# A change to a kernel

A Trainium2 kernel in raw Bass. Each change is traced through the code before it is run; then its result is given, and at the end why.

## The inputs

From the reference program:

~~~python
D_MODEL = 1024
BATCH = 1
SEQ = 1024
DEPTH = 1
GRID_W = 64
CTX_LEN = 256
A_HEAD_DIM = 64
A_HEADS = D_MODEL // A_HEAD_DIM
A_WIDTH = A_HEADS * A_HEAD_DIM
A_DECAY_LORA = 64
A_ICLR_LORA = 64
A_CONV = 3
R_QK_DIM = 256
R_HEADS = D_MODEL // R_QK_DIM
R_V_DIM = 2 * R_QK_DIM
R_QK_WIDTH = R_HEADS * R_QK_DIM
R_V_WIDTH = R_HEADS * R_V_DIM
R_CHUNK = 128
ROPE_BASE = 10000.0
NORM_EPS = 1e-6
A_GN_EPS = 64e-5
R_GN_EPS = 1e-5
L2_EPS = 1e-12
IN_SIZES = (3 * A_WIDTH, A_WIDTH, 2 * A_DECAY_LORA, 2 * A_ICLR_LORA,
            R_QK_WIDTH, R_QK_WIDTH, R_V_WIDTH, R_V_WIDTH, D_MODEL, D_MODEL)
N_IN = sum(IN_SIZES)
_first_inputs = first_inputs
_narrow_inputs = first_inputs
MIX_WIDTH = D_MODEL
ATTN_HEADS = 4
QK_HEAD_DIM = 64
V_HEAD_DIM = 2 * QK_HEAD_DIM
ATTN_WIDTH = ATTN_HEADS * V_HEAD_DIM
QK_WIDTH = ATTN_HEADS * 2 * QK_HEAD_DIM
ROT_DIM = QK_HEAD_DIM // 4
ROPE_THETA = 500000.0
QBLOCK = 128
RNN_WIDTH = MIX_WIDTH - ATTN_WIDTH
RNN_HEADS = 8
RNN_CONV_WIDTH = 4
def setup_inputs(seed=0):
    out = dict(first_inputs(seed))
    for name, value in second_inputs(seed + 1).items():
        if name != "x":
            out[name + "_2"] = value
    return out
def setup_inputs(seed=0):
    import zlib
    import numpy as np
    out = dict(_drawn_inputs(seed))
    spreads = {}
    factors = {}
    for name, (base, spread) in spreads.items():
        noise = np.random.default_rng([zlib.crc32(name.encode()), seed]).standard_normal(out[name].shape)
        drawn = base * np.exp(spread * noise) if base else spread * noise
        out[name] = jnp.asarray(drawn.astype(out[name].dtype))
    for name, factor in factors.items():
        out[name] = (out[name] * factor).astype(out[name].dtype)
    return out
~~~

## The kernel

This version passes the check below. Parts that the changes do not touch are left out, as marked.

~~~python
from contextlib import ExitStack
import numpy as np
import concourse.bass as bass
from concourse import mybir
F32 = mybir.dt.float32
F32R = mybir.dt.float32r
I32 = mybir.dt.int32
ALU = mybir.AluOpType
ACT = mybir.ActivationFunctionType
AX = mybir.AxisListType
P = 128
D = 1024
T = 1024
TC = 256
TA = T + TC
KT = D // P
CH = 256
EPS = 1e-6
HALF = 512
# ... lines 20 to 27 left out
COL = {}
_n = 0
for _name, _w in PARAMS:
    COL[_name] = _n
    _n += _w
N_PAR = _n
NBUF = 2
class Steps:
    def __init__(self, eng, sem, it=0, per=0, base=0):
        self.eng, self.sem, self.it, self.per, self.base, self.n = eng, sem, it, per, base, 0
    def done(self, ins):
        self.n += 1
        ins.then_inc(self.sem, 1)
        return ins
    def wait(self, back=0):
        self.eng.wait_ge(self.sem, self.it * self.per + (self.base + self.n - back))
# ... lines 44 to 51 left out
class Ring:
    def __init__(self, nc, ctx):
        self.nc, self.uses = nc, 0
        sem = lambda n: ctx.enter_context(nc.semaphore(n))
        self.full = [sem(f"w_full{b}") for b in range(NBUF)]
        self.free, self.cut, self.begun = sem("w_free"), sem("w_cut"), sem("w_begun")
        self.hi_done, self.held = sem("w_hi"), sem("w_held")
        self.base = 0
        self.split_base = 0
    def place(self, ctx, split=False):
        self.uses += 1
        self.buf = ctx.enter_context(self.nc.sbuf_tensor(f"w_ring{self.uses}", [P, NBUF, KT, CH], F32))
        if split:
            self.hl = ctx.enter_context(self.nc.sbuf_tensor(f"w_split{self.uses}", [P, NBUF, 2, KT, CH], F32R))
    def load(self, eng, src, i, per, l, split=False):
        if split:
            eng.wait_ge(self.cut, i * per + (self.split_base + l + 1))
        else:
            eng.wait_ge(self.free, i * per + (self.base - self.split_base + l + 1))
        b = (self.base + l) % NBUF
        eng.dma_start(self.buf[:, b], src).then_inc(self.full[b], 16)
    def landed(self, eng, i, per, l):
# ... lines 74 to 88 stand in the diff
        raw = self.buf[:, base % NBUF]
        if scalar:
            self.landed(eng, 0, 0, 0)
            self.nc.scalar.activation(hi, raw, ACT.Copy).then_inc(self.hi_done, 1)
        else:
            eng.wait_ge(self.hi_done, n + 1)
            self.nc.vector.tensor_tensor(lo, raw, hi.bitcast(F32), ALU.subtract).then_inc(self.cut, 1)
    def split_ready(self, pe, i, per, l):
        n = self.split_base + l
        pe.wait_ge(self.cut, i * per + (n + 1 + NBUF))
        return self.hl[:, n % NBUF, 0], self.hl[:, n % NBUF, 1]
    def end(self, chunks, split=False):
        self.base += chunks
        self.split_base += chunks if split else 0
def product3(nc, dst, a, b, start, stop, first=None):
    mm = nc.tensor.matmul(dst, a[0], b[0], start=start, stop=False)
    if first is not None:
# ... lines 106 to 137 stand in the diff
                nc.gpsimd.memset(ones[:], 1.0).then_inc(ones_set, 1)
            @block.scalar
# ... lines 140 to 163 stand in the diff
                for k in range(KT):
# ... lines 165 to 187 stand in the diff
                nc.vector.memset(eps[:, 0:1], EPS).then_inc(eps_set, 1)
                dve.wait_ge(tanh_ready, 1)
                s.done(nc.vector.tensor_scalar(gate[:], gate[:], 0.5, 0.5, ALU.mult, ALU.add))
# ... lines 191 to 222 stand in the diff
def tiles_of(i):
    c = 1 + 3 * (i // 2)
    return {"k": 2 * c + i % 2, "v": 2 * c + 2 + i % 2, "r": 2 * c + 4 + i % 2}
def project(nc, G, ring, uhl, w_in, w_rv, w_lora, proj, v_tok, X):
    COLS = [(0, HALF), (HALF, HALF), (2 * HALF, TC)]
    NB, NS = 6, 4
    NF, NV = N_PROJ // 2, RV // CH
    TT = TA // P
    only_x = {3 * g + 3 for g in range(4)} | set(range(17, NF))
    jobs = [(l, m, *COLS[c]) for l in range(NF) for m in range(2) for c in range(2 if l in only_x else 3)]
    jobs += [(NF + l, t, 0, CH) for l in range(NV) for t in range(TT)]
    NJ = len(jobs)
    first = {}
    for j in reversed(range(NJ)):
        first[jobs[j][0]] = j
# ... lines 238 to 246 left out
    who = [jobs[j][1] if kinds[j] == "lora" else 1 if kinds[j] in ("sigmoid", "silu") else j % 2 for j in range(NJ)]
    nth = [sum(who[a] == who[j] for a in range(j + 1)) for j in range(NJ)]
# ... lines 249 to 255 stand in the diff
        at += len(SLOTS[part])
    assert at < NJ
    AT = {j: [] for j in range(NJ + 1)}
    for n, (i, part) in enumerate(UNITS):
# ... lines 260 to 262 left out
    with ExitStack() as ctx:
        sb = lambda n, s: ctx.enter_context(nc.sbuf_tensor("pr_" + n, s, F32))
        sem = lambda n: ctx.enter_context(nc.semaphore("pr_" + n))
        par, epsv, cst = G["par"], G["eps"], G["cst"]
        K = lambda n: cst[:, CST[n] * P:(CST[n] + 1) * P]
# ... lines 268 to 274 stand in the diff
        AR = [sb(f"AR{x}", [P, 4, 2, P]) for x in range(2)]
# ... lines 276 to 278 left out
        by = lambda t: t.rearrange("p (a b) -> p a b", b=P)
        made, begun, tanh = sem("made"), ring.begun, sem("tanh")
        taken = [sem("taken_act"), sem("taken_dve")]
        stored = [sem(f"stored{b}") for b in range(NS)]
        raw_in, wl_in, padded, der_ready = [sem(f"raw_in{b}") for b in range(3)], sem("wl_in"), sem("padded"), sem("der_ready")
# ... lines 284 to 301 left out
        with nc.Block() as block:
            @block.sync
            def _(sp):
                def load(l):
                    ring.load(sp, w_in[l] if l < NF else w_rv[l - NF], 0, 0, l, split=True)
# ... lines 307 to 347 left out
                def store_bon(n):
                    i, part = UNITS[n]
# ... lines 350 to 357 stand in the diff
                    if j and kinds[j - 1] != "lora":
# ... lines 359 to 373 left out
                for b in range(NS):
                    sp.wait_ge(stored[b], stores(b, NJ))
# ... lines 376 to 379 left out
            @block.gpsimd
# ... lines 381 to 388 stand in the diff
                def dense(j):
                    l, m, c, w = jobs[j]
# ... lines 391 to 440 left out
            def _(act):
# ... lines 442 to 500 left out
                def powers(n, x):
# ... lines 502 to 509 left out
                    did("act", A(AR[x][:, 0:nt, 0], eA[0], ACT.Exp, scale=eA[1]), n, f"eA{x}")
                    if part < 2:
                        did("act", A(AR[x][:, 0:nt, 1], eR[0], ACT.Exp, scale=eR[1]), n, f"eR{x}")
# ... lines 513 to 522 stand in the diff
            def _(dve):
                V = nc.vector
                def take(j):
# ... lines 526 to 530 left out
                    if kinds[j] == "lora":
                        V.tensor_copy(lo[:, 1, c:c + w], src).then_inc(taken[1], 1)
# ... lines 533 to 582 left out
                def portion(n, p):
# ... lines 584 to 621 left out
                            did("dve", V.scalar_tensor_tensor(bon[:], bon[:], PC("r_k", i), r_[:], ALU.mult, ALU.mult), n, "bon")
# ... lines 623 to 629 stand in the diff
                V.memset(half[:], -W_DECAY / 2).then_inc(der_ready, 1)
                V.tensor_copy(by(chunk[:]), rep(K("chunk"), 4)).then_inc(der_ready, 1)
                for y, q in ((0, "w0"), (1, "a0")):
                    V.tensor_scalar(der[:, y], par[:, COL[q]:COL[q] + 16], 0.5, None, ALU.mult).then_inc(der_ready, 1)
                V.tensor_scalar(der[:, 2, 0:8], par[:, COL["k_a"]:COL["k_a"] + 8], 0.5, None, ALU.mult).then_inc(der_ready, 1)
                V.tensor_scalar(der[:, 2, 8:16], par[:, COL["k_a"]:COL["k_a"] + 8], -0.5, 1.0, ALU.mult, ALU.add).then_inc(der_ready, 1)
                V.tensor_scalar(der[:, 3, 0:8], par[:, COL["k_a"]:COL["k_a"] + 8], -1.0, 2.0, ALU.mult, ALU.add).then_inc(der_ready, 1)
# ... lines 637 to 642 stand in the diff
class Marks:
    def __init__(self, nc, ctx, name, names):
        self.sem = ctx.enter_context(nc.semaphore(name)) if ctx is not None else nc.alloc_semaphore(name)
# ... lines 646 to 653 left out
    def done(self, ins, name):
        assert self.names[self.n % len(self.names)] == name, (self.names[self.n % len(self.names)], name)
        self.n += 1
        ins.then_inc(self.sem, 1)
    def wait(self, eng, i, name):
        eng.wait_ge(self.sem, i * len(self.names) + self.at[name])
CST = {n: k for k, n in enumerate(
    ["ident", "ident64", "heads64", "after", "from", "before", "upto", "chunk", "rot", "ahead", "behind", "up", "down",
     "row", "rest"] + [f"lev{m}" for m in range(7)])}
def constants():
    p, f = np.arange(P)[:, None], np.arange(P)[None, :]
    t = {"ident": p == f, "ident64": p % 64 == f % 64, "heads64": p // 64 == f // 64,
         "after": f > p, "from": f >= p, "before": f < p, "upto": f <= p,
         "chunk": (f > 0) & (p >= 0),
         "rot": (p == f + 64) * -1.0 + (f == p + 64) * 1.0,
         "ahead": np.maximum(f - p, 0), "behind": np.maximum(p - f, 0),
         "up": f + 1 + 0 * p, "down": P - f + 0 * p, "row": p + 0 * f, "rest": P - 1 - p + 0 * f}
    for m in range(7):
        t[f"lev{m}"] = 1.0 * (p == f) - 1.0 * ((p >> (m + 1) == f >> (m + 1)) & (p >> m != f >> m))
    return np.concatenate([t[n] for n in CST], axis=1).astype(np.float32)
# ... lines 674 to 679 left out
def rwkv(nc, G, proj, Xd, oa):
    with nc.cleanup_on_exit(), ExitStack() as ctx:
        sb = lambda n, s, d=F32: ctx.enter_context(nc.sbuf_tensor("b_" + n, s, d))
        sem = lambda n: nc.alloc_semaphore("b_" + n)
        cst, par = G["cst"], G["par"]
# ... lines 685 to 714 left out
        ps = ctx.enter_context(nc.psum_tensor("b_ps", [P, 8, HALF], F32))
# ... lines 716 to 742 left out
        data_in, fin_in, stored = [sem("data_in0"), sem("data_in1")], sem("fin_in"), sem("stored")
        set_up, s_zero = sem("set_up"), [sem("s_zero_fwd"), sem("s_zero_bwd")]
        UNITS_B = [(i, n) for i in range(HP) for n in range(5)]
        before = lambda i, n: (i, n - 1) if n else (i - 1, 4)
        after = lambda i, n: ((i, n + 1) if n < 4 else (i + 1, 0)) if (i, n) != UNITS_B[-1] else None
# ... lines 748 to 753 left out
                def load(i):
                    b = i % 2
                    if i >= 2:
                        for x in range(2):
                            B[x]["dve"].wait(sp, i - 2, "4.QT")
                    for x in range(2):
                        sp.dma_start(AR[b][x][:], Xd["AR"][i, x, :, 0:8]).then_inc(data_in[b], 16)
                        sp.dma_start(AC[b][x][:], Xd["AR"][i, x, :, 8:10, 0]).then_inc(data_in[b], 16)
                        sp.dma_start(Bt[b][x][:], Xd["B"][i, x]).then_inc(data_in[b], 16)
                        sp.dma_start(Kt[b][x][:], Xd["K"][i, x]).then_inc(data_in[b], 16)
                    sp.dma_start(Vv[b][:], Xd["V"][i]).then_inc(data_in[b], 16)
# ... lines 765 to 1081 left out
                V.tensor_copy(ident_r[:], K("ident")).then_inc(set_up, 1)
                for x in range(2):
                    V.tensor_copy(tri[x][0][:], rep(K("ident"), 4)).then_inc(set_up, 1)
                    V.tensor_copy(tri[x][1][:], rep(K("ident"), 4)).then_inc(set_up, 1)
# ... lines 1086 to 1101 left out
                    dve_t.done(V.tensor_tensor(t, t, osq[:], ALU.mult), "on")
# ... lines 1103 to 1185 left out
def rope_2d():
    half = 64
    freqs = np.float32(10000.0) ** (-np.arange(half, dtype=np.float32) / np.float32(half))
    out = np.zeros((P, 2, 2, T), np.float32)
    for a, pos in enumerate((np.repeat(np.arange(T // 64), 64), np.tile(np.arange(64), T // 64))):
        ang = freqs[:, None] * pos[None, :].astype(np.float32)
        out[:, 0, a] = np.tile(np.cos(ang), (2, 1))
        out[:, 1, a] = np.tile(np.sin(ang), (2, 1))
    return out
def retention(nc, G, proj, v_tok, rope, orr):
    with ExitStack() as ctx:
        sb = lambda n, s: ctx.enter_context(nc.sbuf_tensor("c_" + n, s, F32))
        sem = lambda n: ctx.enter_context(nc.semaphore("c_" + n))
        cst, par, epsv = G["cst"], G["par"], G["eps"]
# ... lines 1200 to 1210 left out
        on = sb("on", [P, 4, HALF])
# ... lines 1212 to 1216 left out
        ps = ctx.enter_context(nc.psum_tensor("c_ps", [P, 8, HALF], F32))
# ... lines 1218 to 1236 left out
        qk_in, v_in, gr_in, cs_in, stored = sem("qk_in"), sem("v_in"), sem("gr_in"), sem("cs_in"), sem("stored")
# ... lines 1238 to 1361 left out
                                    mm = nc.tensor.transpose(ps[:, 6 + f % 2, tt * P:(tt + 1) * P], on[:, tt, f * P:(f + 1) * P], K("ident"))
# ... lines 1363 to 1435 left out
def columns_out(nc, pe, ring, chunks, rhl, ps, made, bank_free, first=0):
    for c in range(first, first + chunks):
        hi, lo = ring.split_ready(pe, 0, 0, c)
# ... lines 1439 to 1447 left out
        self.nc, self.base = nc, 0
# ... lines 1449 to 1451 left out
    def lo(self, dve, hl, k, src, n=None):
        dve.wait_ge(self.hi_ready, self.base + (k if n is None else n) + 1)
        self.nc.vector.tensor_tensor(hl[1][:, k], src, hl[0][:, k].bitcast(F32), ALU.subtract).then_inc(self.lo_ready, 1)
    def wait(self, eng, tiles):
        eng.wait_ge(self.lo_ready, self.base + tiles)
# ... lines 1457 to 1459 left out
        self.src, self.w, self.dst, self.how, self.scale = src, w, dst, how, scale
# ... lines 1461 to 1466 left out
def accumulate(nc, G, ring, name, parts, init=None, out_dram=None):
    with ExitStack() as ctx:
        sem = lambda n: ctx.enter_context(nc.semaphore(f"{name}_{n}"))
        NP_ = len(parts)
        raw = ctx.enter_context(nc.sbuf_tensor(f"{name}_raw", [P, 2, T], F32))
        a = [[ctx.enter_context(nc.sbuf_tensor(f"{name}_{n}{b}", [P, HK, T], F32R)) for n in ("hi", "lo")] for b in range(2)]
# ... lines 1473 to 1482 left out
            stored = sem("stored")
        ps = ctx.enter_context(nc.psum_tensor(f"{name}_ps", [P, 8, HALF], F32))
        cut = G["cut"]
        ring.place(ctx, split=True)
        with nc.Block() as block:
            @block.sync
            def _(sp):
                ring.load(sp, parts[0].w[0], 0, 0, 0, split=True)
                for p, part in enumerate(parts):
                    if not part.on_chip:
                        for k in range(HK):
                            n = HK * p + k
                            if n >= 2:
                                cut.wait(sp, n - 1)
                            sp.dma_start(raw[:, n % 2], part.src[k]).then_inc(raw_in[n % 2], 16)
                            if p == 0 and k == 2:
                                ring.load(sp, part.w[1], 0, 0, 1, split=True)
                    if p or part.on_chip:
                        for g in range(p == 0, 2):
                            ring.load(sp, part.w[g], 0, 0, 2 * p + g, split=True)
                    if p == 0 and init is not None:
# ... lines 1504 to 1511 stand in the diff
                        pool.dma_start(out_dram[m], parts[-1].dst[:, m]).then_inc(stored, 16)
                    pool.wait_ge(stored, 16 * KT)
# ... lines 1514 to 1521 left out
            def _(act):
                def hi(p, k):
# ... lines 1524 to 1533 left out
                for k in range(HK):
                    hi(0, k)
                    if k == 1:
# ... lines 1537 to 1542 stand in the diff
                            gate_in(KT * gates.index(p) + m + 2)
            @block.tensor
            def _(pe):
                for p in range(NP_):
                    hl = a[p % 2]
# ... lines 1548 to 1563 left out
            def _(dve):
# ... lines 1565 to 1575 left out
                for p, part in enumerate(parts):
                    for m in range(KT):
# ... lines 1578 to 1591 left out
                        if p in gates:
# ... lines 1593 to 1596 left out
                            if part.into is not None:
                                s.done(ins)
# ... lines 1599 to 1604 stand in the diff
                if gates:
                    dve.wait_ge(gated, KT * len(gates))
        cut.base += HK * NP_
        ring.end(2 * NP_, split=True)
class NormSems:
    def __init__(self, nc, ctx):
        sem = lambda m: ctx.enter_context(nc.semaphore(f"norm_{m}"))
        self.sq, self.summed, self.root, self.scaled, self.done, self.stored = (
            sem(m) for m in ("sq", "summed", "root", "scaled", "done", "stored"))
        self.base = {"k": 0, "r": 0, "scaled": 0, "stored": 0}
def rms(nc, G, name, src, dst, w_col, n=KT, per_tile=False, out_dram=None, factor=None, src_dram=None, hl=None):
    with ExitStack() as ctx:
        N = G["norm"]
        sq = ctx.enter_context(nc.sbuf_tensor(f"{name}_sq", [P, 2, T], F32))
        rstd = ctx.enter_context(nc.sbuf_tensor(f"{name}_rstd", [P, 2 if per_tile else 1, T], F32))
        ps = ctx.enter_context(nc.psum_tensor(f"{name}_ps", [P, 4, HALF], F32))
        src_in = ctx.enter_context(nc.semaphore(f"{name}_in")) if src_dram is not None else None
        cut = G["cut"]
# ... lines 1623 to 1658 left out
                        mm = nc.tensor.matmul(ps[:, 2 * (r % 2) + h], G["ones"][:], sq[:, k % 2, h * HALF:(h + 1) * HALF],
                                              start=per_tile or k == 0, stop=per_tile or k == n - 1)
# ... lines 1661 to 1674 left out
                        V.scalar_tensor_tensor(dst[:, k], src[:, k], G["par"][:, col:col + 1], rstd[:, r % 2],
                                               ALU.mult, ALU.mult).then_inc(N.done, 1)
# ... lines 1677 to 1713 left out
def project_2(nc, G, ring, hl, w, w_v, qk, v, xr, gr):
    with ExitStack() as ctx:
        sem = lambda n: ctx.enter_context(nc.semaphore(f"p2_{n}"))
        ps = ctx.enter_context(nc.psum_tensor("p2_ps", [P, 8, HALF], F32))
        made, taken = sem("made"), [sem("taken_act"), sem("taken_dve")]
        padded = sem("padded")
        ring.place(ctx, split=True)
# ... lines 1721 to 1726 stand in the diff
                return v[:, (j - 32) % 8, (j - 32) // 8 * CH:(j - 32) // 8 * CH + CH]
            if t < 8:
                return qk[:, t, cols]
            if t < 12:
                return xr[:, t - 8, LRU_PAD + cols.start:LRU_PAD + cols.stop]
            return gr[:, t - 12, cols]
        with nc.Block() as block:
            @block.sync
            def _(sp):
                for n in range(10):
                    ring.load(sp, w[n] if n < 8 else w_v[n - 8], 0, 0, n, split=True)
# ... lines 1738 to 1745 stand in the diff
                def bank_free(j):
# ... lines 1747 to 1749 left out
                for c in range(2):
                    hi, lo = ring.split_ready(pe, 0, 0, 8 + c)
# ... lines 1752 to 1760 left out
            def _(act):
                ring.split_first(act, True)
                for j in range(48):
# ... lines 1764 to 1769 stand in the diff
                ring.split_first(dve, False)
                for j in range(48):
# ... lines 1772 to 1777 stand in the diff
    with ExitStack() as ctx:
        sem = lambda m: ctx.enter_context(nc.semaphore(f"hr_{m}"))
        sb = lambda n, s: ctx.enter_context(nc.sbuf_tensor("hr_" + n, s, F32))
        sq, rstd, cs, tmp = sb("sq", [P, 2, T]), sb("rstd", [P, 2, T]), sb("cs", [P, 2, T]), sb("tmp", [P, T])
        ps = ctx.enter_context(nc.psum_tensor("hr_ps", [P, 8, HALF], F32))
        K = lambda n: G["cst"][:, CST[n] * P:(CST[n] + 1) * P]
        sq_ready, summed, root, rec, normed, turned, step, cs_in, tmp_ready, done = (
            sem(m) for m in ("sq", "summed", "root", "rec", "normed", "turned", "step", "cs", "tmp", "done"))
# ... lines 1786 to 1839 left out
                    V.scalar_tensor_tensor(qk[:, k], qk[:, k], G["par"][:, col:col + 1], rstd[:, k % 2],
                                           ALU.mult, ALU.mult).then_inc(normed, 1)
# ... lines 1842 to 1849 left out
        sem = lambda m: ctx.enter_context(nc.semaphore(f"at_{m}"))
        sb = lambda n, s: ctx.enter_context(nc.sbuf_tensor("at_" + n, s, F32))
# ... lines 1852 to 1855 left out
        ps = ctx.enter_context(nc.psum_tensor("at_ps", [P, 8, HALF], F32))
# ... lines 1857 to 1935 left out
                s.done(V.tensor_tensor(lp[:], G["par"][:, c0:c0 + 4:2], G["par"][:, c0 + 1:c0 + 4:2], ALU.mult))
# ... lines 1937 to 1950 left out
                    s.done(V.tensor_scalar(dg[:, b], K("ident"), rc[:, b, 0:1], None, ALU.mult))
# ... lines 1952 to 1969 left out
        sem = lambda m: ctx.enter_context(nc.semaphore(f"lr_{m}"))
        sb = lambda n, s: ctx.enter_context(nc.sbuf_tensor("lr_" + n, s, F32))
# ... lines 1972 to 1974 left out
        sp_ = sb("sp", [P, 3, RT])
        ps = ctx.enter_context(nc.psum_tensor("lr_ps", [P, 4, HALF], F32))
        par = G["par"]
        w_in, e_ready, l_ready, hb_ready, step, conv, gates, th_a, th_x, la, ex, tn, dn, root, done = (
            sem(m) for m in ("w", "e", "l", "hb", "step", "conv", "gates", "th_a", "th_x", "la", "ex", "tn", "dn", "root", "done"))
# ... lines 1980 to 2071 left out
FT = 24
PADF = 2
def up(nc, G, ring, hl, w_up, ff):
    with ExitStack() as ctx:
        sem = lambda m: ctx.enter_context(nc.semaphore(f"up_{m}"))
        raw = ctx.enter_context(nc.sbuf_tensor("up_raw", [P, 2, PADF + T], F32))
        gc = ctx.enter_context(nc.sbuf_tensor("up_gc", [P, 2, T], F32))
        vc = ctx.enter_context(nc.sbuf_tensor("up_vc", [P, 2, T], F32))
        ps = ctx.enter_context(nc.psum_tensor("up_ps", [P, 8, HALF], F32))
        made, taken, padded, step, convolved, gelu, done = (
            sem(m) for m in ("made", "taken", "padded", "step", "convolved", "gelu", "done"))
        stored = [sem("stored0"), sem("stored1")]
        ring.place(ctx, split=True)
        par = G["par"]
        R, UP = FT // 4, 4
# ... lines 2087 to 2104 stand in the diff
                            n = 2 * l + m
                            rows = slice(m * P, (m + 1) * P)
                            pe.wait_ge(taken, i * (2 * UP) + (n + 1))
                            for c in range(2):
                                cols = slice(c * HALF, (c + 1) * HALF)
                                for k in range(KT):
                                    mm = product3(nc, ps[:, (2 * n + c) % 8], (hi[:, k, rows], lo[:, k, rows]),
                                                  (hl[0][:, k, cols], hl[1][:, k, cols]), k == 0, k == KT - 1,
                                                  ring.begun if m == 0 and c == 0 and k == 0 else None)
                            mm.then_inc(made, 1)
# ... lines 2115 to 2122 stand in the diff
                            act.wait_ge(made, i * (2 * UP) + (n + 1))
# ... lines 2124 to 2148 stand in the diff
                            s.wait()
# ... lines 2150 to 2155 stand in the diff
        ring.end(FT, split=True)
SCRATCH = "Internal"
def build(nc, din, out):
    with ExitStack() as ctx:
        sb = lambda n, s: ctx.enter_context(nc.sbuf_tensor(n, s, F32))
        G = {"par": sb("par", [P, N_PAR]), "ones": sb("ones", [P, P]), "mod": sb("mod", [P, 24, 2]),
             "eps": sb("eps", [P, 8]), "cst": sb("cst", [P, len(CST) * P]), "par_dram": din["par"], "cst_dram": din["cst"]}
        dram = lambda n, s: nc.dram_tensor(n, s, F32, kind=SCRATCH).ap()
# ... lines 2164 to 2166 left out
        ff = dram("ff", [FT, P, T])
# ... lines 2168 to 2170 left out
        ring = Ring(nc, ctx)
        G["held"] = ring.held
# ... lines 2173 to 2182 stand in the diff
        PROJ = lambda t0: [proj[t0 + m, :, 0:T] for m in range(KT)]
        with ExitStack() as c1:
# ... lines 2185 to 2188 left out
            accumulate(nc, G, ring, "ra", parts_of(merged, din["w_out"], other, "scale", on_chip=True,
                                                   scale=lambda m: G["mod"][:, 16 + m, 0:1]),
# ... lines 2191 to 2233 left out
def layouts(z):
# ... lines 2235 to 2237 left out
    def chunks(w, ch=CH):
        k, m = w.shape
        return np.ascontiguousarray(w.reshape(k // P, P, m // ch, ch).transpose(2, 1, 0, 3))
# ... lines 2241 to 2269 left out
    return {
        "a_w_out": parts(z["a_w_out"]), "r_w_out": parts(z["r_w_out"]),
        "w_out": parts(z["w_out"]), "w_in_2": chunks(np.concatenate([w2[:, :1024], w2[:, 1536:]], axis=1)),
        "w_v_2": chunks(w2[:, 1024:1536]), "cst2": constants_2(), "rope1": rope_partial(),
# ... lines 2274 to 2280 stand in the diff
def kernel(**inputs):
# ... lines 2282 to 2285 left out
    din = {n: nc.dram_tensor(f"in_{n}", a.shape, mybir.dt.from_np(a.dtype), kind="ExternalInput").ap()
# ... lines 2287 to 2292 left out
~~~

## The check

Each version is built for the chip and then run in the instruction-level simulator with its race detector on. The run must end, and the outputs must be finite and agree with the reference within bounds. A version can fail by a data race, a semaphore race, a deadlock, NaN or inf, wrong values, a read of memory that it has not written, or a refusal by the build. The simulator fills memory that was never written with NaN and refuses most reads of bytes that still belong to an earlier tile.

## Change 1, to the kernel above

~~~diff
--- before.py
+++ after.py
@@ -74,15 +74,16 @@
         n = self.base + l
         eng.wait_ge(self.full[n % NBUF], i * (16 * per // NBUF) + 16 * (n // NBUF + 1))
         return self.buf[:, n % NBUF]
-    def split(self, pool, i, per, l):
+    def split_hi(self, act, l):
         n = self.split_base + l
-        raw = self.landed(pool, i, per, l)
-        pool.wait_ge(self.begun, i * per + (n + 1))
+        raw = self.landed(act, 0, 0, l)
+        act.wait_ge(self.begun, n + 1)
+        self.nc.scalar.activation(self.hl[:, n % NBUF, 0], raw, ACT.Copy).then_inc(self.hi_done, 1)
+    def split_lo(self, dve, l):
+        n = self.split_base + l
         hi, lo = self.hl[:, n % NBUF, 0], self.hl[:, n % NBUF, 1]
-        pool.nop().then_inc(self.held, 1)
-        self.nc.gpsimd.tensor_scalar(hi, raw, 1.0, None, ALU.mult).then_inc(self.hi_done, 1)
-        pool.wait_ge(self.hi_done, i * per + (n + 1))
-        self.nc.gpsimd.tensor_tensor(lo, raw, hi.bitcast(F32), ALU.subtract).then_inc(self.cut, 1)
+        dve.wait_ge(self.hi_done, n + 1)
+        self.nc.vector.tensor_tensor(lo, self.buf[:, (self.base + l) % NBUF], hi.bitcast(F32), ALU.subtract).then_inc(self.cut, 1)
     def split_first(self, eng, scalar):
         n, base = self.split_base, self.base
         hi, lo = self.hl[:, n % NBUF, 0], self.hl[:, n % NBUF, 1]
@@ -106,32 +107,43 @@
         mm.then_inc(first, 1)
     nc.tensor.matmul(dst, a[0], b[1], start=False, stop=False)
     return nc.tensor.matmul(dst, a[1], b[0], start=False, stop=stop)
-def norm_inputs(nc, G, ring, xT, ada_w, u, uhl):
-    NC = 3 * D // CH
+NA = 4
+def norm_inputs(nc, G, ring, xT, ada_w, w_first, u, uhl):
+    MS, MT = 16, 24
     with ExitStack() as ctx:
         sb = lambda n, s: ctx.enter_context(nc.sbuf_tensor(n, s, F32))
         sem = lambda n: ctx.enter_context(nc.semaphore(n))
         par, ones, mod, eps = G["par"], G["ones"], G["mod"], G["eps"]
         cond = sb("cond", [P, KT, 2])
         gate = sb("cond_gate", [P, 2, KT])
-        sq = sb("sq", [P, 2, TA])
-        rstd = sb("rstd", [P, TA])
-        row = sb("ada_row", [2, 3 * D])
-        ps = ctx.enter_context(nc.psum_tensor("ps_norm", [P, 6, HALF], F32))
-        row_ready = sem("row_ready")
-        x_in, par_in, cst_in, ones_set, eps_set = sem("x_in"), sem("par_in"), sem("cst_in"), sem("ones_set"), sem("eps_set")
+        sq = sb("sq", [P, TA])
+        rstd = sq
+        aw = sb("ada", [P, NA, KT, P])
+        ps = ctx.enter_context(nc.psum_tensor("ps_norm", [P, 4, HALF], F32))
+        x_in = [sem(f"x_in{b}") for b in range(2)]
+        ada_in = [sem(f"ada_in{b}") for b in range(NA)]
+        par_in, cst_in, ones_set, eps_set = sem("par_in"), sem("cst_in"), sem("ones_set"), sem("eps_set")
         tanh_ready, dve_step, sq_ready, sq_summed = sem("tanh_ready"), sem("n_dve"), sem("sq_ready"), sem("sq_summed")
-        cond_ready, ada_done, root_ready = sem("cond_ready"), sem("ada_done"), sem("root_ready")
+        cond_ready, ada_used, ada_done, root_ready = sem("cond_ready"), sem("ada_used"), sem("ada_done"), sem("root_ready")
         u_ready, cut = sem("u_ready"), G["cut"]
         conds = par[:, COL["c"]:COL["c"] + 16].rearrange("p (a b) -> p a b", a=2)
         with nc.Block() as block:
             @block.sync
             def _(sp):
+                def load_ada(m):
+                    if m >= NA:
+                        sp.wait_ge(ada_used, m - NA + 1)
+                    sp.dma_start(aw[:, m % NA], ada_w[m]).then_inc(ada_in[m % NA], 16)
                 sp.dma_start(par[:], G["par_dram"]).then_inc(par_in, 16)
+                for k in range(KT):
+                    sp.dma_start(u[:, k], xT[:, k]).then_inc(x_in[k % 2], 16)
+                for m in range(MS):
+                    load_ada(m)
+                for l in range(NBUF):
+                    ring.load(sp, w_first[l], 0, 0, l, split=True)
+                for m in range(MS, MT):
+                    load_ada(m)
                 sp.dma_start(G["cst"][:], G["cst_dram"]).then_inc(cst_in, 16)
-                sp.dma_start(u[:], xT).then_inc(x_in, 16)
-                for n in range(NC):
-                    ring.load(sp, ada_w[n], 0, 0, n)
                 sp.wait_ge(cst_in, 16)
             @block.gpsimd
             def _(pool):
@@ -140,24 +152,23 @@
             def _(act):
                 act.wait_ge(par_in, 16)
                 nc.scalar.activation(gate[:], conds, ACT.Tanh, scale=0.5).then_inc(tanh_ready, 1)
-                act.wait_ge(x_in, 16)
                 for k in range(KT):
-                    if k >= 2:
-                        act.wait_ge(sq_summed, k - 1)
-                    nc.scalar.activation(sq[:, k % 2], u[:, k], ACT.Square).then_inc(sq_ready, 1)
+                    act.wait_ge(x_in[k % 2], 16 * (k // 2 + 1))
+                    if k:
+                        act.wait_ge(sq_summed, k)
+                    nc.scalar.activation(sq[:], u[:, k], ACT.Square).then_inc(sq_ready, 1)
                 act.wait_ge(sq_summed, KT)
                 act.wait_ge(eps_set, 1)
-                nc.scalar.activation(rstd[:], ps[:, 0:3].rearrange("p a b -> p (a b)")[:, 0:TA], ACT.Sqrt,
+                nc.scalar.activation(rstd[:], ps[:, 0:3].rearrange("p a b -> p (a b)")[:, 0:TA], ACT.Ln,
                                      scale=1.0 / D, bias=eps[:, 0:1]).then_inc(root_ready, 1)
-                for n in range(NC):
-                    act.wait_ge(ring.free, NBUF + n + 1)
-                    nc.scalar.activation(row[:, n * CH:(n + 1) * CH], ps[0:2, 4 + n % 2, 0:CH], ACT.Copy).then_inc(row_ready, 1)
+                act.wait_ge(root_ready, 1)
+                nc.scalar.activation(rstd[:], rstd[:], ACT.Exp, scale=-0.5).then_inc(root_ready, 1)
+                ring.split_first(act, True)
                 for k in range(KT):
                     act.wait_ge(u_ready, 2 * k + 2)
                     cut.hi([uhl[:, 0], uhl[:, 1]], k, u[:, k])
             @block.tensor
             def _(pe):
-                pe.nop().then_inc(ring.free, NBUF)
                 pe.nop().then_inc(ring.cut, NBUF)
                 pe.nop().then_inc(ring.begun, 1)
                 pe.wait_ge(ones_set, 1)
@@ -165,23 +176,17 @@
                     pe.wait_ge(sq_ready, k + 1)
                     for c in range(3):
                         w = min(HALF, TA - c * HALF)
-                        mm = nc.tensor.matmul(ps[:, c, 0:w], ones[:], sq[:, k % 2, c * HALF:c * HALF + w],
+                        mm = nc.tensor.matmul(ps[:, c, 0:w], ones[:], sq[:, c * HALF:c * HALF + w],
                                               start=k == 0, stop=k == KT - 1)
                     mm.then_inc(sq_summed, 1)
                 pe.wait_ge(cond_ready, 1)
-                for n in range(NC):
-                    w_sb = ring.landed(pe, 0, 0, n)
-                    if n >= 2:
-                        pe.wait_ge(row_ready, n - 1)
+                for m in range(MT):
+                    pe.wait_ge(ada_in[m % NA], 16 * (m // NA + 1))
                     for k in range(KT):
-                        mm = nc.tensor.matmul(ps[0:2, 4 + n % 2, 0:CH], cond[:, k, :], w_sb[:, k, :], start=k == 0, stop=k == KT - 1)
-                    mm.then_inc(ring.free, 1)
-                pe.wait_ge(row_ready, NC)
-                pe.wait_ge(cst_in, 16)
-                for m in range(3 * KT):
-                    mm = nc.tensor.matmul(ps[:, 3, 2 * m:2 * m + 2], row[:, m * P:(m + 1) * P],
-                                          G["cst"][0:2, CST["ident"] * P:CST["ident"] * P + 2], start=True, stop=True)
-                mm.then_inc(ada_done, 1)
+                        mm = nc.tensor.matmul(ps[:, 3, 2 * m:2 * m + 2], aw[:, m % NA, k], cond[:, k, :], start=k == 0, stop=k == KT - 1)
+                    mm.then_inc(ada_used, 1)
+                    if m == MS - 1:
+                        pe.wait_ge(u_ready, 1)
             @block.vector
             def _(dve):
                 s = Steps(dve, dve_step)
@@ -191,32 +196,36 @@
                 s.wait()
                 nc.vector.tensor_tensor(cond[:].rearrange("p k a -> p a k"), gate[:], conds,
                                         ALU.mult).then_inc(cond_ready, 1)
-                dve.wait_ge(root_ready, 1)
-                s.done(nc.vector.reciprocal(rstd[:], rstd[:]))
-                s.wait()
+                dve.wait_ge(root_ready, 2)
                 for k in range(KT):
                     s.done(nc.vector.tensor_tensor(u[:, k], u[:, k], rstd[:], ALU.mult))
-                dve.wait_ge(ada_done, 1)
+                ring.split_first(dve, False)
                 b0, w0 = COL["ada_b"], COL["norm_w"]
-                s.done(nc.vector.tensor_tensor(
-                    mod[:], ps[:, 3, 0:48].rearrange("p (m a) -> p m a", a=2),
-                    par[:, b0:b0 + 24].unsqueeze(2).to_broadcast([P, 24, 2]), ALU.add))
+                def row(m0, m1):
+                    s.done(nc.vector.tensor_tensor(
+                        mod[:, m0:m1, :], ps[:, 3, 2 * m0:2 * m1].rearrange("p (m a) -> p m a", a=2),
+                        par[:, b0 + m0:b0 + m1].unsqueeze(2).to_broadcast([P, m1 - m0, 2]), ALU.add))
+                dve.wait_ge(ada_used, MS)
+                row(0, MS)
                 s.wait()
-                s.done(nc.vector.tensor_scalar(mod[:, 8:16, :], mod[:, 8:16, :], 1.0, None, ALU.add))
+                s.done(nc.vector.scalar_tensor_tensor(
+                    mod[:, 8:16, :], mod[:, 8:16, :], 1.0,
+                    par[:, w0:w0 + 8].unsqueeze(2).to_broadcast([P, 8, 2]), ALU.add, ALU.mult))
                 s.wait()
-                s.done(nc.vector.tensor_tensor(
-                    mod[:, 8:16, :], mod[:, 8:16, :],
-                    par[:, w0:w0 + 8].unsqueeze(2).to_broadcast([P, 8, 2]), ALU.mult))
-                s.wait()
-                for k in range(KT):
+                def modulate(k):
                     for a, lo, hi in ((0, 0, T), (1, T, TA)):
                         nc.vector.tensor_scalar(u[:, k, lo:hi], u[:, k, lo:hi], mod[:, 8 + k, a:a + 1],
                                                 mod[:, k, a:a + 1], ALU.mult, ALU.add).then_inc(u_ready, 1)
+                modulate(0)
                 for k in range(KT):
+                    if k + 1 < KT:
+                        modulate(k + 1)
                     cut.lo(dve, [uhl[:, 0], uhl[:, 1]], k, u[:, k])
+                dve.wait_ge(ada_used, MT)
+                row(MS, MT)
+                s.wait()
                 cut.wait(dve, KT)
         cut.base += KT
-        ring.end(NC)
 PARTS = [(0, HALF), (HALF, HALF), (T, TC)]
 UNITS = [(i, part) for i in range(KT) for part in range(3)]
 N_PORT = 10
@@ -249,7 +258,7 @@
     gates = [sum(kinds[a] in ("sigmoid", "silu") for a in range(j + 1)) for j in range(NJ)]
     kept = [j for j in range(NJ) if kinds[j] != "lora"]
     stores = lambda b, upto: 16 * sum(1 for a in kept if a <= upto and a % NS == b)
-    SLOTS = {0: [[p] for p in range(9)], 1: [[p] for p in range(9)], 2: [[0], [1], [2], [3], [4], [5, 6], [7, 8]]}
+    SLOTS = {0: [[p] for p in range(8)] + [[], [8]], 1: [[p] for p in range(8)] + [[], [8]], 2: [[0], [1], [2], [3], [4], [5, 6], [7, 8]]}
     START, at = [], 27
     for i, part in UNITS:
         START.append(at)
@@ -268,7 +277,6 @@
         PC = lambda n, i: par[:, COL[n] + i:COL[n] + i + 1]
         ps = ctx.enter_context(nc.psum_tensor("pr_ps", [P, 8, HALF], F32))
         stage = sb("stage", [P, NS, HALF])
-        ring.place(ctx, split=True)
         lo, wl = sb("lo", [P, 2, TA]), sb("wl", [P, 2, P])
         raw = [sb("raw0", [P, 3, HALF + 2]), sb("raw1", [P, 3, HALF + 2]), sb("raw2", [P, 2, TC + 2])]
         k_, v_, r_, kk, bon, chunk = (sb(n, [P, HALF]) for n in ("k", "v", "r", "kk", "bon", "chunk"))
@@ -350,8 +358,6 @@
                     t0, w = PARTS[part]
                     was("dve", sp, n, "bonv")
                     sp.dma_start(X["bonv"][i, :, t0:t0 + w], bon[:]).then_inc(out_bon, 16)
-                load(0)
-                load(1)
                 for j in range(NJ + 1):
                     if j < NJ and first[jobs[j][0]] == j and jobs[j][0] + 2 < NF + NV:
                         load(jobs[j][0] + 2)
@@ -381,8 +387,6 @@
             def _(pool):
                 for t in raw:
                     nc.gpsimd.memset(t[:], 0.0).then_inc(padded, 1)
-                for l in range(1, NF + NV):
-                    ring.split(pool, 0, 0, l)
             @block.tensor
             def _(pe):
                 mmul = nc.tensor.matmul
@@ -513,10 +517,11 @@
                     if x or part < 2:
                         was("act", act, n, f"eA{x}" if x else f"eR{x}")
                     did("act", A(c, eB[0], ACT.Exp, scale=eB[1]), n, f"eB{x}")
-                ring.split_first(act, True)
                 act.wait_ge(der_ready, 8)
                 for j in range(NJ):
                     take(j)
+                    if j == first[jobs[j][0]] and jobs[j][0] + 1 < NF + NV:
+                        ring.split_hi(act, jobs[j][0] + 1)
                     for n, p in AT[j]:
                         portion(n, p)
             @block.vector
@@ -623,7 +628,6 @@
                     elif p == 8 and x_part:
                         was("pe", dve, n, "bon")
                         did("dve", V.tensor_tensor(bon[:], ps[:, 7], v_[:], ALU.mult), n, "bonv")
-                ring.split_first(dve, False)
                 a, b = COL["r_k"], COL["r_ln_b"] + 16
                 V.tensor_scalar(par[:, a:b], par[:, a:b], 0.5, None, ALU.mult).then_inc(der_ready, 1)
                 V.memset(epsv[:, 1:2], 1e-12).then_inc(der_ready, 1)
@@ -637,6 +641,8 @@
                 dve.wait_ge(der_ready, 9)
                 for j in range(NJ):
                     take(j)
+                    if j == first[jobs[j][0]] + 1 and jobs[j][0] + 1 < NF + NV:
+                        ring.split_lo(dve, jobs[j][0] + 1)
                     for n, p in AT[j]:
                         portion(n, p)
         ring.end(NF + NV, split=True)
@@ -1504,8 +1510,6 @@
                         sp.dma_start(init[0][:], init[1]).then_inc(init_in, 16)
             @block.gpsimd
             def _(pool):
-                for c in range(1, 2 * NP_):
-                    ring.split(pool, 0, 0, c)
                 if out_dram is not None:
                     for m in range(KT):
                         pool.wait_ge(taken, 16 * (NP_ - 1) + 2 * m + 2)
@@ -1537,6 +1541,8 @@
                         ring.split_first(act, True)
                 for p in range(NP_):
                     for m in range(KT):
+                        if m % 4 == 0 and 2 * p + m // 4 + 1 < 2 * NP_:
+                            ring.split_hi(act, 2 * p + m // 4 + 1)
                         if m % 2 == 0 and p + 1 < NP_:
                             hi(p + 1, m // 2)
                         if p in gates and KT * gates.index(p) + m + 2 < KT * len(gates):
@@ -1599,6 +1605,8 @@
                                 s.wait()
                                 ins = V.tensor_tensor(part.into[:, m], part.into[:, m], dst[:, m], ALU.add)
                             ins.then_inc(gated, 1)
+                        if m % 4 == 0 and 2 * p + m // 4 + 1 < 2 * NP_:
+                            ring.split_lo(dve, 2 * p + m // 4 + 1)
                         if m % 2 and p + 1 < NP_:
                             lo(p + 1, m // 2)
                 dve.wait_ge(taken, 16 * NP_)
@@ -1721,6 +1729,7 @@
         who = [j % 2 if j < 24 or j >= 32 else 0 for j in range(48)]
         nth = [sum(who[a] == who[j] for a in range(j + 1)) for j in range(48)]
         width = lambda j: HALF if j < 32 else CH
+        begins = {4 * c: c for c in range(9)}
         def place(j):
             t, cols = j // 2, slice((j % 2) * HALF, (j % 2 + 1) * HALF)
             if j >= 32:
@@ -1738,8 +1747,6 @@
             @block.gpsimd
             def _(pool):
                 nc.gpsimd.memset(xr[:, :, 0:LRU_PAD], 0.0).then_inc(padded, 1)
-                for n in range(1, 10):
-                    ring.split(pool, 0, 0, n)
                 pool.wait_ge(padded, 1)
             @block.tensor
             def _(pe):
@@ -1764,6 +1771,8 @@
                     if who[j] == 0:
                         act.wait_ge(made, j + 1)
                         nc.scalar.activation(place(j), ps[:, j % 8, 0:width(j)], ACT.Gelu_apprx_tanh if 24 <= j < 32 else ACT.Copy).then_inc(taken[0], 1)
+                    if j in begins:
+                        ring.split_hi(act, begins[j] + 1)
                 act.wait_ge(taken[0], nth[max(j for j in range(48) if who[j] == 0)])
             @block.vector
             def _(dve):
@@ -1772,6 +1781,8 @@
                     if who[j] == 1:
                         dve.wait_ge(made, j + 1)
                         nc.vector.tensor_copy(place(j), ps[:, j % 8, 0:width(j)]).then_inc(taken[1], 1)
+                    if j - 1 in begins:
+                        ring.split_lo(dve, begins[j - 1] + 1)
                 dve.wait_ge(taken[1], nth[47])
         ring.end(10, split=True)
 def head_rms_rope(nc, G, qk, cst2, rope):
@@ -2087,18 +2098,16 @@
         with nc.Block() as block:
             @block.sync
             def _(sp):
-                with sp.Fori(0, R) as i:
+                for i in range(R):
                     for l in range(UP):
-                        ring.load(sp, w_up[bass.ds(i * UP + l, 1)].rearrange("a p k c -> p (a k) c"), i, UP, l, split=True)
+                        ring.load(sp, w_up[i * UP + l], i, UP, l, split=True)
             @block.gpsimd
             def _(pool):
                 nc.gpsimd.memset(raw[:, :, 0:PADF], 0.0).then_inc(padded, 1)
-                with pool.Fori(0, R) as i:
-                    for l in range(UP):
-                        ring.split(pool, i, UP, l)
+                pool.wait_ge(padded, 1)
             @block.tensor
             def _(pe):
-                with pe.Fori(0, R) as i:
+                for i in range(R):
                     for l in range(UP):
                         hi, lo = ring.split_ready(pe, i, UP, l)
                         for m in range(2):
@@ -2115,8 +2124,9 @@
             @block.scalar
             def _(act):
                 act.nop().then_inc(taken, 4)
+                ring.split_first(act, True)
                 act.wait_ge(padded, 1)
-                with act.Fori(0, R) as i:
+                for i in range(R):
                     for l in range(UP):
                         for m in range(2):
                             n = 2 * l + m
@@ -2124,25 +2134,28 @@
                             act.wait_ge(convolved, i * (2 * UP) + (n + 1))
                             nc.scalar.activation(raw[:, m, PADF:], ps[:, 2 * n % 8:2 * n % 8 + 2].rearrange("p a b -> p (a b)"),
                                                  ACT.Copy).then_inc(taken, 1)
+                            if m == 0 and i * UP + l + 1 < FT:
+                                ring.split_hi(act, i * UP + l + 1)
                         act.wait_ge(convolved, i * (2 * UP) + (2 * l + 3))
                         nc.scalar.activation(gc[:, l % 2], gc[:, l % 2], ACT.Gelu_apprx_tanh).then_inc(gelu, 1)
                         act.wait_ge(done, i * UP + (l + 1))
-                        act.dma_start(ff[bass.ds(i * UP + l, 1)].rearrange("a p t -> (a p) t"), vc[:, l % 2]).then_inc(stored[l % 2], 16)
+                        act.dma_start(ff[i * UP + l], vc[:, l % 2]).then_inc(stored[l % 2], 16)
                 for b in range(2):
                     act.wait_ge(stored[b], 8 * FT)
             @block.vector
             def _(dve):
                 V = nc.vector
                 dve.nop().then_inc(convolved, 2)
-                with dve.Fori(0, R) as i:
+                ring.split_first(dve, False)
+                for i in range(R):
                     s = Steps(dve, step, i, 4 * UP)
                     for l in range(UP):
                         for m in range(2):
                             n = 2 * l + m
                             dst = gc[:, l % 2] if m == 0 else vc[:, l % 2]
-                            col = lambda j: par[:, bass.ds(i * UP + (COL["conv_f_w"] + 2 * FT * j + FT * m + l), 1)]
-                            bias = par[:, bass.ds(i * UP + (COL["conv_f_b"] + FT * m + l), 1)]
-                            if m == 1:
+                            col = lambda j: par[:, i * UP + l + COL["conv_f_w"] + 2 * FT * j + FT * m:][:, 0:1]
+                            bias = par[:, i * UP + l + COL["conv_f_b"] + FT * m:][:, 0:1]
+                            if m == 1 and i * UP + l >= 2:
                                 dve.wait_ge(stored[l % 2], i * (8 * UP) + 16 * (l // 2))
                             dve.wait_ge(taken, i * (2 * UP) + (n + 5))
                             s.done(V.tensor_scalar(dst, raw[:, m, 0:T], col(0), bias, ALU.mult, ALU.add))
@@ -2150,6 +2163,8 @@
                             s.done(V.scalar_tensor_tensor(dst, raw[:, m, 1:1 + T], col(1), dst, ALU.mult, ALU.add))
                             s.wait()
                             V.scalar_tensor_tensor(dst, raw[:, m, 2:2 + T], col(2), dst, ALU.mult, ALU.add).then_inc(convolved, 1)
+                            if m == 0 and i * UP + l + 1 < FT:
+                                ring.split_lo(dve, i * UP + l + 1)
                         dve.wait_ge(gelu, i * UP + (l + 1))
                         dve.wait_ge(convolved, i * (2 * UP) + (2 * l + 4))
                         V.tensor_tensor(vc[:, l % 2], gc[:, l % 2], vc[:, l % 2], ALU.mult).then_inc(done, 1)
@@ -2173,10 +2188,10 @@
         G["norm"], G["cut"] = NormSems(nc, ctx), Cut(nc, ctx)
         with ExitStack() as c1:
             uhl = c1.enter_context(nc.sbuf_tensor("uhl", [P, 2, KT, TA], F32R))
+            ring.place(c1, split=True)
             with ExitStack() as c2:
                 u = c2.enter_context(nc.sbuf_tensor("u", [P, KT, TA], F32))
-                ring.place(c2)
-                norm_inputs(nc, G, ring, din["xT"], din["ada_w"], u, uhl)
+                norm_inputs(nc, G, ring, din["xT"], din["ada_w"], din["w_in"], u, uhl)
             project(nc, G, ring, uhl, din["w_in"], din["w_rv"], din["w_lora"], proj, v_tok, X)
         rwkv(nc, G, proj, X, oa)
         retention(nc, G, proj, v_tok, din["rope2d"], orr)
@@ -2274,7 +2289,7 @@
         "w_gate_a": diagonal(np.asarray(z["w_gate_a_2"])[0]), "w_gate_x": diagonal(np.asarray(z["w_gate_x_2"])[0]),
         "w_out_2": parts(z["w_out_2"]), "w_up": chunks(up), "w_down": parts(z["w_down_2"]),
         "par": np.ascontiguousarray(par), "xT": np.ascontiguousarray(tok.T.reshape(KT, P, TA).transpose(1, 0, 2)),
-        "ada_w": chunks(np.asarray(z["ada_w"])[0]), "w_in": chunks(w_in), "w_rv": chunks(part["v"]), "cst": constants(), "rope2d": rope_2d(),
+        "ada_w": chunks(np.asarray(z["ada_w"])[0], P), "w_in": chunks(w_in), "w_rv": chunks(part["v"]), "cst": constants(), "rope2d": rope_2d(),
         "w_lora": np.ascontiguousarray(np.stack([np.asarray(z["a_w_up"])[0].reshape(P, HP, P), np.asarray(z["a_a_up"])[0].reshape(P, HP, P)],
                                                 axis=1).transpose(2, 0, 1, 3)),
     }
~~~

### Trace

1. Hunks in order.
 - Ring: `split` on Pool becomes `split_hi` (ScalarE, `hi_done`) and `split_lo` (VectorE, `cut`). The `held` nop goes.
 - `norm_inputs`: `sq` has one slot and `rstd = sq`. `aw` has 4 slots, with `ada_in[4]`, `ada_used` and `x_in[2]`. PSUM shrinks to banks 0-3, `ring.free` goes unused, Ln/Exp replace Sqrt/reciprocal, and `row` is done in two parts.
 - `project`: `SLOTS` gains an empty slot, and the first loads and first split move into `norm_inputs`.
 - `accumulate`, `project_2`, `up`: Pool splits move to ScalarE and VectorE; `up` is unrolled.
 - `build`: the ring is placed in `c1`. `layouts`: `ada_w` in chunks of 128.

2. Ring slots. Could `split_hi` overwrite a slot in use? Chunk n waits `begun >= n + 1`. The initial nop gives 1 and each chunk adds 1 at its first matmul, so chunk n-1 has begun. TensorE matmuls complete in program order, so chunk n-2 is finished and slot n%2 is free. `split_lo` waits `hi_done >= n + 1`, which follows ScalarE's `landed`. `load` l waits `cut >= l+1`: l=0 and 1 pass on the initial 2, and l=2 needs 3, chunk 0's lo, which follows its hi. The raw slot is ordered too.

3. `held`: the printed lines show no wait on it beyond `G["held"] = ring.held`. A reader in a left-out line cannot be judged.

4. x loads: `sp.dma_start(u[:, k], xT[:, k]).then_inc(x_in[k % 2], 16)` for k=0..7, with no wait between them. `x_in[0]` gets k=0,2,4,6 and `x_in[1]` gets k=1,3,5,7. ScalarE does `act.wait_ge(x_in[k % 2], 16 * (k // 2 + 1))`: k=0 waits for 16, k=2 for 32, k=6 for 64. Does 16 mean that k=0 landed? The Trainium skill's DMA page says a DMA's 16 comes as separate increments from engines that finish independently, that completion is not FIFO per issuing engine, and that two DMAs in flight on one semaphore can fill each other's count. With k=0 and k=2 both in flight, early increments of k=2 can complete 16 while part of `u[:, 0]` is outstanding.

5. Does another line close it? Only `par` precedes these loads on `sp`, and its semaphore is not waited on by `sp`. `sq_summed` delays ScalarE but not the DMAs, all of which are issued at the start. Only the last value on each semaphore, 64, is unambiguous. The other buffers differ: `ada_in[m % NA]` load m waits `ada_used >= m - 3`, so its predecessor was consumed, and accumulate's `raw_in[n % 2]` has `cut.wait(sp, n - 1)`. The old single `x_in` had one DMA. The wait on `x_in` stays open: different increments can meet it.

6. The rest of `norm_inputs`. `sq` single slot: `act.wait_ge(sq_summed, k)` before k, so TensorE has read it. Ln writes `sq` after `sq_summed` reaches KT=8; Exp in place waits `root_ready` 1, and VectorE waits 2. Bank 3: VectorE's `row(0, MS)` reads while TensorE stops after m=15 on `u_ready >= 1`, which comes only after `modulate(0)`, itself behind `row` and `s.wait()`. The second `row` waits for 24. No bank collision there; ScalarE reads banks 0-2 while TensorE writes bank 3.

7. Cycle check there: `load_ada(15)` needs `ada_used` 12, then ring loads 0 and 1, then `load_ada(16)` needs 13. ScalarE's `split_first` needs chunk 0, VectorE's needs `hi_done`, and m=16 needs `u_ready`. TensorE reaches 16 without any of these, so the chain runs forward.

8. SBUF bytes per partition in `c2`: uhl 81920, ring buffer 16384, split 32768, u 40960, aw 16384, sq 5120, cst 22×512=11264, dm 640, ones 512, mod 192, eps 32, cond and gate 128. The sum is 206304, plus 4·N_PAR. About 208 KiB is about 212,800, which leaves about 6,500 bytes, or about 1,600 parameter columns; the widths of `PARAMS` are left out, but the visible ones total a few hundred.

9. `project`: units take 8·(10+10+7)=216 slots from 27, ending at 243. N_PROJ is not printed; by the sizes NF is about 41, giving 190 jobs plus 80 for v, so NJ is near 270 and the assert holds. `split_hi(l+1)` waits on chunk l beginning at job first[l]; earlier portions on ScalarE are already issued, so no cycle shows.

10. `accumulate`: at p=0, m=0, chunk 1's hi waits for chunk 0 to begin. Chunk 2's load sits behind the raw loads of part 1, whose last wait is met by `lo(1, 1)` at m=3 (with HK=4), ahead of the split at m=4. `project_2`: `begins` 4c covers jobs 0 to 32, and chunk 9 is split after job 32, ahead of its use at 40.

11. `up`: `split_hi(l+1)` after ScalarE's m=0 copy needs chunk l begun, which `made` already implies. VectorE's lo follows its m=0 convolution. The last, chunk 23, is split at 22. The skipped `stored` wait for the first two chunks had value 0.

12. Weighing: the other rewired semaphores close. The x loads do not: four ungated DMAs share each `x_in`, and intermediate values are waited on. The same hole also leaves the Square read of `u[:, k]` unordered with its load, but the ambiguous wait is the root and comes first, at k=0. A semaphore race is forecast; the doubt is whether the detector treats DMAs of one queue as ordered.

Verdict before the run: it fails with a semaphore race (chance of passing: 22 in 100).

### Result

The version failed with a semaphore race.

~~~text
SemaphoreRace: Activation (I-119) waits for semaphore $115 x_in0 >= 16, which can be met by SP (I-53) (incremented it to 16) and also by SP (I-59) (incremented it to 64): on hardware the wait may pass after either.
~~~

## Trying a fix

Step 4 found this fault: Activation's wait `x_in0 >= 16` is for SP's load k=0 (I-53), and I-59, which takes the count to 64, fits k=6. Each load can be given its own count. One semaphore per tile supplies that while all eight loads stay ungated.

~~~diff
--- before.py
+++ after.py
@@ -121,5 +121,5 @@
         aw = sb("ada", [P, NA, KT, P])
         ps = ctx.enter_context(nc.psum_tensor("ps_norm", [P, 4, HALF], F32))
-        x_in = [sem(f"x_in{b}") for b in range(2)]
+        x_in = [sem(f"x_in{b}") for b in range(KT)]
         ada_in = [sem(f"ada_in{b}") for b in range(NA)]
         par_in, cst_in, ones_set, eps_set = sem("par_in"), sem("cst_in"), sem("ones_set"), sem("eps_set")
@@ -137,5 +137,5 @@
                 sp.dma_start(par[:], G["par_dram"]).then_inc(par_in, 16)
                 for k in range(KT):
-                    sp.dma_start(u[:, k], xT[:, k]).then_inc(x_in[k % 2], 16)
+                    sp.dma_start(u[:, k], xT[:, k]).then_inc(x_in[k], 16)
                 for m in range(MS):
                     load_ada(m)
@@ -154,5 +154,5 @@
                 nc.scalar.activation(gate[:], conds, ACT.Tanh, scale=0.5).then_inc(tanh_ready, 1)
                 for k in range(KT):
-                    act.wait_ge(x_in[k % 2], 16 * (k // 2 + 1))
+                    act.wait_ge(x_in[k], 16)
                     if k:
                         act.wait_ge(sq_summed, k)
~~~

Each `x_in[k]` receives exactly one load's 16 increments, so only the landing of `u[:, k]` can meet its wait. `ada_in` and the ring's `full` stay safe, since each later load waits for the earlier one's consumer. The patch takes six more semaphores inside `norm_inputs`, a small number beside the 256 on the core, of which some are reserved. The remaining risk is a second fault in the many moved splits, or an unseen reader of `held`; the printed orders all close, so passing is likely. Chance of passing: 80 in 100.

The patched version passed the check.

The pass confirms the cause: with one count per load, the printed wait can be met by one DMA only. The patch cures the fault and gives up nothing of the change: all eight x loads still go out without a wait between them, for six more semaphores. The check reported no other semaphore that needs the same mending. The patched version was not run on a chip.

## Why change 1 failed

A wait for at least a count of DMA increments is safe from a DMA's increment it did not count only if that increment is ordered after the wait, or after the increments that were counted. Nothing ordered the later x loads in either way.

The Trainium skill's DMA page gives the ground: the 16 are separate increments from engines that finish independently, and DMAs of one issuing engine need not complete in FIFO order. Before the change, one DMA loaded all of `u` on one `x_in`, so 16 was its full count.

A chip would be exposed too: Square could read part of `u[:, 0]` before it lands. The skill's DMA page reports stale partitions, observed on trn2 when two DMAs in flight share a semaphore.

The trace in hindsight. The forecast before the first run was right. Steps 4 and 5 decided it: the loads are ungated, they share `x_in`, and 16, 32 and 48 are each ambiguous, while 64 is the full count.

Step 9 rested on unprinted `N_PROJ` and `RV`, step 10 on HK=4, and step 8 on the unprinted `PARAMS` widths. Step 3 left `held` open.

The unordered Square read of `u[:, k]` in step 12 has the same root, and the patched version does not have it. That version's pass settles, for the checker, the doubts on space, `held` and the moved splits.

To carry over. When one load is cut into several DMAs on one semaphore, a wait for less than their whole count is safe only if each DMA that it does not count is ordered after the wait, or after the completion of the DMAs that it counts. Otherwise wait for the whole count, or give each DMA its own semaphore.
